# A change to a kernel

A Trainium2 kernel in raw Bass. Each change is traced through the code before it is run; then its result is given, and at the end why.

## The inputs

From the reference program:

~~~python
D_MODEL = 1024
BATCH = 1
SEQ = 1024
DEPTH = 1
DEC_BATCH = 8
DEC_SEQ = 1
PAST_LEN = 4096
PAGE_SIZE = 128
MLA_HEADS = 8
Q_LORA = 384
KV_LORA = 256
QK_NOPE = 64
QK_ROPE = 32
V_HEAD = 64
Q_BLOCK = 128
RET_HEADS = 4
RET_DK = 128
RET_DV = 256
RET_CHUNK = 128
PEER_HEADS = 8
N_KEYS = 128
N_EXPERTS = N_KEYS * N_KEYS
PEER_DQ = 256
PEER_TOPK = 16
PEER_BLOCK = 128
ROPE_BASE = 10000.0
EPS = 1e-6
IN_WIDTH = Q_LORA + KV_LORA + QK_ROPE + 2 * RET_HEADS * RET_DK + 2 * RET_HEADS * RET_DV + 2 * D_MODEL
kernel_name = 'hybrid_mla_retention_peer_step'
_drawn_inputs = setup_inputs
def setup_inputs(seed: int = 0) -> dict:
    key = jax.random.key(seed)
    ks = jax.random.split(key, 24)
    f32 = jnp.float32
    n_pages = PAST_LEN // PAGE_SIZE
    n_phys = (DEC_BATCH * n_pages * 5) // 4
    def nrm(k, shape, scale):
        return jax.random.normal(k, shape, f32) * scale
    def gain(k, shape):
        return 1.0 + 0.02 * jax.random.normal(k, shape, f32)
    page_table = jax.random.permutation(ks[5], n_phys)[: DEC_BATCH * n_pages].reshape(DEC_BATCH, n_pages).astype(jnp.int32)
    return {
        'x_prompt': nrm(ks[0], (BATCH, SEQ, D_MODEL), 1.0),
        'x_sample': nrm(ks[1], (DEC_BATCH, DEC_SEQ, D_MODEL), 1.0),
        'cache_ckv': nrm(ks[2], (DEPTH, n_phys, PAGE_SIZE, KV_LORA), 1.0),
        'cache_krope': nrm(ks[3], (DEPTH, n_phys, PAGE_SIZE, QK_ROPE), 1.0),
        'state_ret': nrm(ks[4], (DEPTH, DEC_BATCH, RET_HEADS, RET_DK, RET_DV), RET_DK ** -0.5),
        'page_table': page_table,
        'attn_norm_g': gain(ks[6], (DEPTH, D_MODEL)),
        'w_in': nrm(ks[7], (DEPTH, D_MODEL, IN_WIDTH), D_MODEL ** -0.5),
        'q_norm_g': gain(ks[8], (DEPTH, Q_LORA)),
        'w_uq': nrm(ks[9], (DEPTH, Q_LORA, MLA_HEADS * (QK_NOPE + QK_ROPE)), Q_LORA ** -0.5),
        'kv_norm_g': gain(ks[10], (DEPTH, KV_LORA)),
        'w_uk': nrm(ks[11], (DEPTH, KV_LORA, MLA_HEADS, QK_NOPE), KV_LORA ** -0.5),
        'w_uv': nrm(ks[12], (DEPTH, KV_LORA, MLA_HEADS, V_HEAD), KV_LORA ** -0.5),
        'ret_norm_g': gain(ks[13], (DEPTH, RET_HEADS * RET_DV)),
        'w_oa': nrm(ks[14], (DEPTH, MLA_HEADS * V_HEAD, D_MODEL), (MLA_HEADS * V_HEAD) ** -0.5),
        'w_ob': nrm(ks[15], (DEPTH, RET_HEADS * RET_DV, D_MODEL), (RET_HEADS * RET_DV) ** -0.5),
        'w_out': nrm(ks[16], (DEPTH, D_MODEL, D_MODEL), D_MODEL ** -0.5),
        'ffn_norm_g': gain(ks[17], (DEPTH, D_MODEL)),
        'peer_w_q': nrm(ks[18], (DEPTH, D_MODEL, PEER_HEADS * PEER_DQ), D_MODEL ** -0.5),
        'peer_sub_keys': nrm(ks[19], (DEPTH, 2, PEER_HEADS, N_KEYS, PEER_DQ // 2), (PEER_DQ // 2) ** -0.5),
        'peer_u': nrm(ks[20], (DEPTH, N_EXPERTS, D_MODEL), D_MODEL ** -0.5),
        'peer_v': nrm(ks[21], (DEPTH, N_EXPERTS, D_MODEL), PEER_HEADS ** -0.5),
        'final_norm_g': gain(ks[22], (D_MODEL,)),
    }
def setup_inputs(seed=0):
    import zlib
    import numpy as np
    out = dict(_drawn_inputs(seed))
    spreads = {}
    factors = {'cache_krope': 2.79,
     'q_norm_g': 8.0,
     'kv_norm_g': 2.738,
     'ret_norm_g': 10.425,
     'final_norm_g': 7.679,
     'ffn_norm_g': 4.343}
    for name, (base, spread) in spreads.items():
        noise = np.random.default_rng([zlib.crc32(name.encode()), seed]).standard_normal(out[name].shape)
        drawn = base * np.exp(spread * noise) if base else spread * noise
        out[name] = __import__('jax').numpy.asarray(drawn.astype(out[name].dtype))
    for name, factor in factors.items():
        out[name] = (out[name] * factor).astype(out[name].dtype)
    return out
~~~

## The kernel

This version passes the check below. Parts that the changes do not touch are left out, as marked.

~~~python
from contextlib import ExitStack
import numpy as np
import concourse.bass as bass
from concourse import mybir
ALU = mybir.AluOpType
ACT = mybir.ActivationFunctionType
F32 = mybir.dt.float32
I32 = mybir.dt.int32
U32 = mybir.dt.uint32
AX = mybir.AxisListType.X
ds = bass.ds
P = 128
EPS = 1e-6
ROPE_BASE = 10000.0
TOPK = 16
NEG = -1e30
GELU_C = float(np.sqrt(2.0 / np.pi))
GELU_A = 0.044715
RSQRT_MAGIC = 1597463007.0
class Signal:
    def __init__(self, sem, per):
        self.sem, self.per = sem, per
    def wait(self, eng, t, k=None):
        value = t * self.per + (self.per if k is None else k)
        if isinstance(value, int) and value <= 0:
            return
        eng.wait_ge(self.sem, value)
class Link:
    def __init__(self, sem):
        self.sem, self.k = sem, 0
    def __call__(self, eng, ins):
        ins.then_inc(self.sem, 1)
        self.k += 1
        eng.wait_ge(self.sem, self.k)
    def mark(self, ins):
        ins.then_inc(self.sem, 1)
        self.k += 1
    def join(self, eng):
        eng.wait_ge(self.sem, self.k)
class Jobs:
    def __init__(self, filled, drained, order, banks, blocks, before=None):
        self.filled, self.drained, self.banks, self.before, self.blocks = filled, drained, banks, before, blocks
        self.at, self.fills, self.total, fills = {}, {}, 0, 0
        for t, name, n in order:
            self.at[t, name], self.fills[t, name] = self.total, fills
            self.total += n
            fills += 0 if name in blocks else n
    def bank(self, t, name, i=0):
        return self.banks[(self.at[t, name] + i) % len(self.banks)]
    def may_fill(self, pe, t, name, i=0):
        j = self.at[t, name] + i
        if self.before is not None and j < len(self.banks):
            pe.wait_ge(self.before.drained, self.before.total)
        if j >= len(self.banks):
            pe.wait_ge(self.drained, j + 1 - len(self.banks))
    def wait_filled(self, eng, t, name, i=0):
        assert name not in self.blocks
        eng.wait_ge(self.filled, self.fills[t, name] + i + 1)
    def wait_drained(self, eng, t, name, i=0):
        if t >= 0:
            eng.wait_ge(self.drained, self.at[t, name] + i + 1)
def program(nc, a, out, const):
    _, SEQ, D = a["x_prompt"].shape
    NB = a["x_sample"].shape[0]
    _, NPHYS, PAGE, KVL = a["cache_ckv"].shape
    ROPE = a["cache_krope"].shape[3]
    _, _, RH, RDK, RDV = a["state_ret"].shape
    NPAGES = a["page_table"].shape[1]
    QL = a["q_norm_g"].shape[1]
    NH = a["w_uk"].shape[2]
    NOPE = a["w_uk"].shape[3]
    VH = a["w_uv"].shape[3]
    _, _, PH, NK, PD = a["peer_sub_keys"].shape
    assert PAGE == P and NK == P and PD == P and RDK == P and D == 1024 and NB == 8
    HD = NOPE + ROPE
    T = SEQ // P
    KC = D // P
    QC = QL // P
    SCALE = float(HD) ** -0.5
    O_CKV, O_KR = QL, QL + KVL
    O_RQ = O_KR + ROPE
    O_RV = O_RQ + 2 * RH * RDK
    O_RG = O_RV + RH * RDV
    O_GA = O_RG + RH * RDV
    RING = 8
    w_in, w_uq, w_oa, w_ob, w_out, w_q = (a[n][0] for n in ("w_in", "w_uq", "w_oa", "w_ob", "w_out", "peer_w_q"))
    BW = 512
    stream = [("linA", w_in, c, min(BW, O_RG - c)) for c in range(0, O_RG, BW)]
    NA = len(stream)
    stream += [("uq", w_uq, c, min(BW, NH * HD - c)) for c in range(0, NH * HD, BW)]
    NU = len(stream) - NA
# ... lines 92 to 97 left out
    WSLOTS = 4
    KPS = 2
# ... lines 100 to 109 left out
    def used_through(t, name, i):
        return sum(load_at[t, name, i])
    with ExitStack() as ctx:
        def sb(name, words, dt=F32):
            return ctx.enter_context(nc.sbuf_tensor(name, [P, words], dt))
        def sem(name):
            return ctx.enter_context(nc.semaphore(name))
        def signal(name, per=1):
            return Signal(sem(name), per)
        def grid(ap, n):
            return ap.rearrange("p (a b) -> p a b", a=n)
# ... lines 121 to 138 left out
        KV = sb("KV", max(NH * SEQ, NPAGES * KVL) + max(T * NH * VH, NPAGES * ROPE + 3072))
        VAT = max(NH * SEQ, NPAGES * KVL)
# ... lines 141 to 155 left out
        WK = sb("WK", max(4 * D, NPAGES * P) + 8)
# ... lines 157 to 189 left out
        def cut(words):
            cuts.append(cuts[-1] + words)
            assert cuts[-1] <= NH * P
            return qt[:, cuts[-2]:cuts[-1]]
# ... lines 194 to 211 left out
        PS = ctx.enter_context(nc.psum_tensor("PS", [P, 8 * 512], F32))
# ... lines 213 to 222 left out
        def prob_groups(t):
            return -(-(t + 1) // 4)
# ... lines 225 to 232 left out
        A = Jobs(sem("act_filled"), sem("act_drained"), a_order, bank[0:3], blocks)
        DJ = Jobs(sem("dve_filled"), sem("dve_drained"),
                 [(t, n, c) for t in range(T) for n, c in (("retA", 1), ("stateU", 1), ("score", NH), ("out", 2), ("pscore", 2))],
                 [PS[:, 4 * 512:6 * 512]], blocks)
        KJ = Jobs(sem("keys_filled"), sem("keys_drained"), [(0, "keys", 4)], bank[0:4], blocks)
# ... lines 238 to 240 left out
        AS = Jobs(sem("s_act_filled"), sem("s_act_drained"), [(0, n, c) for n, c in s_names], bank[0:2], blocks, A)
        DS = Jobs(sem("s_dve_filled"), sem("s_dve_drained"), [(0, "out", 2), (0, "pscore", 2)], [PS[:, 4 * 512:6 * 512]],
# ... lines 243 to 256 left out
        ret_squares = signal("ret_squares")
        ret_rstd = signal("ret_rstd")
        ret_normed = signal("ret_normed", RH)
        ret_gated = signal("ret_gated")
        merged = signal("merged")
        x2_normed = signal("x2_normed")
        q_rstd_in = signal("q_rstd_in")
        top_shifted = signal("top_shifted")
        top_exp = signal("top_exp")
        chosen = signal("chosen")
        committed = signal("committed")
        ckv_stored = sem("ckv_stored")
        fd = Link(sem("front_steps"))
        pdl = Link(sem("expert_steps"))
        gate_pool, gate_dve, gate_pe, gate_sp = (sem(f"{e}_passed") for e in ("pool", "dve", "pe", "sp"))
        row_in = [sem(f"row_arrived{i}") for i in range(RING)]
        u_used = signal("u_used", P)
        v_pe_used = signal("v_pe_used", P // SHARE)
        v_dve_used = signal("v_dve_used", P - P // SHARE)
        NPAIR = PH * TOPK
        STEPS = T * NPAIR + LAG
        turns = []
        for s in range(STEPS):
            turns += [("u", s)] if s < T * NPAIR else []
            turns += [("v", s - LAG)] if s >= LAG else []
        turn_of = {turn: i for i, turn in enumerate(turns)}
        def row_slot(kind, n):
            i = turn_of[kind, n] % RING
            return rows[:, i * D:(i + 1) * D]
        def wait_row(eng, kind, n):
            i = turn_of[kind, n]
            eng.wait_ge(row_in[i % RING], 16 * (i // RING + 1))
        def wait_row_free(eng, i):
            if i < RING:
                return
            kind, n = turns[i - RING]
            if kind == "u":
                eng.wait_ge(u_used.sem, n + 1)
            elif n % SHARE == SHARE - 1:
                eng.wait_ge(v_pe_used.sem, n // SHARE + 1)
            else:
                eng.wait_ge(v_dve_used.sem, n // SHARE + 1)
        gelu_in = signal("gelu_in", PH)
        coefs_ready = signal("coefs_ready", PH)
        diag_ready = signal("diag_ready", P // SHARE)
        gelu_tanh = signal("gelu_tanh", PH)
        sums_read = signal("sums_read", 2)
        y_ready = signal("y_ready")
        y_stored = sem("y_stored")
        state_out = sem("state_out")
        table_in = sem("table_in")
        s_state_in = signal("s_state_in", 16)
        s_state_new = signal("s_state_new")
        s_state_stored = signal("s_state_stored", 16)
        s_masked = signal("s_masked", 2)
        s_outer = signal("s_outer")
        s_oret = signal("s_oret")
        s_oret_added = signal("s_oret_added", 2)
        s_zero = sem("s_zero")
        s_ret_sum = sem("s_ret_sum")
        s_staged = signal("s_staged", 4)
        NCH = NPAGES // 4
# ... lines 319 to 343 left out
        def sp_blocks(sp, t, name):
            for i in range(count[name]):
                n0, k = load_at[t, name, i]
                for n in range(n0, n0 + k):
                    _, _, w, k0, kn, c, wd = loads[n]
                    if n >= WSLOTS:
                        sp.wait_ge(w_used, n + 1 - WSLOTS)
                    at = (n % WSLOTS) * KPS * BW
                    sp.dma_start(wbuf[:, at:at + kn * wd].rearrange("p (k c) -> p k c", k=kn),
                                 w[k0 * P:(k0 + kn) * P, c:c + wd].rearrange("(k p) c -> p k c", p=P)
                                 ).then_inc(w_in_s[n % WSLOTS], 16)
        def sp_rope(sp, t):
            q_roped.wait(sp, t - 1)
            sp.dma_start(ropeb[:, :], const["rope"][ds(t * P, P), :]).then_inc(rope_in.sem, 16)
        def sp_residual(sp, t):
            sp.wait_ge(y_stored, 16 * max(t - 1, 0))
            if t == T:
                sp.dma_start(xr[t % 2][0:NB, :], a["x_sample"].rearrange("b s d -> (b s) d")).then_inc(xr_in.sem, 16)
            else:
                sp.dma_start(xr[t % 2][:, :], a["x_prompt"][0][ds(t * P, P), :]).then_inc(xr_in.sem, 16)
        def sp_front(sp, t, sample=False):
            if not sample:
                committed.wait(sp, t - 1)
                sp.dma_start(maskb[:, 0:(t + 1) * P], const["mask"][:, (T - 1 - t) * P:T * P]).then_inc(mask_in.sem, 16)
# ... lines 368 to 383 left out
            for name in ("oa", "gate", "out", "wq"):
                sp_blocks(sp, t, name)
            if not sample:
                sp_rope(sp, t + 1)
                sp_blocks(sp, t + 1, "linA")
        def sp_store_y(sp, t, n=P):
            y_ready.wait(sp, t)
            dst = (out["y_p"][0][ds(t * P, P), :] if n == P else out["y_s"].rearrange("b s d -> (b s) d"))
            sp.dma_start(dst, xr[t % 2][0:n, :]).then_inc(y_stored, 16)
        def s_state_buf(b):
            return KV[:, VAT + NPAGES * ROPE:VAT + NPAGES * ROPE + RH * RDV]
        def sp_sample(sp):
            pv_done.wait(sp, T - 1)
            def load_state(b):
                sp.dma_start(s_state_buf(b).rearrange("p (h e) -> p h e", h=RH),
                             a["state_ret"][0][ds(b, 1)].rearrange("o h d e -> d (o h) e")).then_inc(s_state_in.sem, 16)
            def load_pages(b, c):
                numbers = [sp.value_load(pages_reg[0:1, ds(b * NPAGES + 4 * c + k, 1)], min_val=0, max_val=NPHYS - 1)
                           for k in range(4)]
                for k, page in enumerate(numbers):
                    p = 4 * c + k
                    sp.dma_start(KV[:, p * KVL:(p + 1) * KVL],
                                 a["cache_ckv"][0][ds(page, 1)].rearrange("o p c -> (o p) c")).then_inc(s_pages[c].sem, 16)
                    sp.dma_start(KV[:, VAT + p * ROPE:VAT + (p + 1) * ROPE],
                                 a["cache_krope"][0][ds(page, 1)].rearrange("o p c -> (o p) c")).then_inc(s_pages[c].sem, 16)
# ... lines 409 to 461 left out
        def pool_gathers(pool):
            for i, (kind, n) in enumerate(turns):
                t, m = divmod(n, NPAIR)
                if kind == "u" and m == 0:
                    chosen.wait(pool, t)
                wait_row_free(pool, i)
                pool.indirect_dma_start(row_slot(kind, n), None, a["peer_u" if kind == "u" else "peer_v"][0],
                                        bass.IndirectOffsetOnAxis(ap=pe_id[t % 2][:, m:m + 1], axis=0)
                                        ).then_inc(row_in[i % RING], 16)
        @block.gpsimd
        def _(pool):
            nc.gpsimd.memset(state[:, :], 0.0).then_inc(zeroed, 1)
            pool.wait_ge(keys_read, 1)
            pool_gathers(pool)
            pool.wait_ge(p_ids, 1)
            for table, places in ((a["peer_u"][0], p_u), (a["peer_v"][0], p_v)):
                for h in range(PH):
                    pool.indirect_dma_start(places[h], None, table, bass.IndirectOffsetOnAxis(ap=p_id[:, h:h + 1], axis=0)
                                            ).then_inc(p_u_in[h] if places is p_u else p_v_in, 16)
        checkpoints = []
        def beside(front, experts, pairs, turns_of_front=FRONT_YIELDS):
            names, done = [], 0
            for i, at_ in enumerate(front):
                upto = min(pairs, (i + 1) * pairs // turns_of_front)
                names.append((at_, upto - done))
                for _ in range(upto - done):
                    next(experts)
                done = upto
            assert len(names) == turns_of_front or pairs == 0, len(names)
            for _ in range(pairs - done):
                next(experts)
            checkpoints.append(names)
        DIAGS = D // P
        def diag(n):
            i = n // SHARE % DIAGS
            return diags[:, i * P:(i + 1) * P]
        def transposes(J, t, pe, name, i, chunks, n=P, m=P):
            J.may_fill(pe, t, name, i)
            b = J.bank(t, name, i)
            for k, src in enumerate(chunks):
                last = nc.tensor.transpose(b[0:m, k * n:(k + 1) * n], src, ident[0:n, 0:n])
            last.then_inc(J.filled, 1)
        def pe_block(pe, J, t, name, i, lhs, bnk=None):
            n0, slots = load_at[t, name, i]
            tj = 0 if t == T else t
            if bnk is None:
                J.may_fill(pe, tj, name, i)
                bnk = J.bank(tj, name, i)[:, 0:loads[n0][6]]
            for n in range(n0, n0 + slots):
                _, _, _, k0, kn, _, wd = loads[n]
                at = (n % WSLOTS) * KPS * BW
                pe.wait_ge(w_in_s[n % WSLOTS], 16 * (n // WSLOTS + 1))
                for j in range(kn):
                    last = nc.tensor.matmul(bnk, lhs[:, (k0 + j) * P:(k0 + j + 1) * P], wbuf[:, at + j * wd:at + (j + 1) * wd],
                                            start=(k0 + j == 0), stop=(n == n0 + slots - 1 and j == kn - 1))
                last.then_inc(w_used, 1)
                if slots == 4 and n == n0 + 1:
                    yield name
            yield name
        def pe_linA(pe, t):
            J, tj = (AS, 0) if t == T else (A, t)
            x_normed.wait(pe, t)
            for i in range(2):
                transposes(J, tj, pe, "xT", i, [xload[:, (4 * i + k) * P:(4 * i + k + 1) * P] for k in range(4)])
            yield "xT"
            J.wait_drained(pe, tj, "xT", 1)
            for i in range(NA):
                yield from pe_block(pe, J, t, "linA", i, xt)
        def pe_front(pe, t, sample=False):
            J, DD = (AS, DS) if sample else (A, DJ)
# ... lines 532 to 536 left out
            transposes(J, tj, pe, "rqT", 0, [rqk[:, h * P:(h + 1) * P] for h in range(RH)])
            if not sample:
                transposes(J, tj, pe, "rkT", 0, [rqk[:, (RH + h) * P:(RH + h + 1) * P] for h in range(RH)])
                J.wait_drained(pe, tj, "ckT")
# ... lines 541 to 595 left out
                def scores(h):
                    DD.may_fill(pe, tj, "score", h)
                    for i in range(0, (t + 1) * P, 512):
                        w = min(512, (t + 1) * P - i)
                        last = nc.tensor.matmul(DD.bank(tj, "score", h)[:, i:i + w], qt[0:HD, h * P:(h + 1) * P],
                                                key_t[0:HD, h, i:i + w], start=True, stop=True)
                    last.then_inc(DD.filled, 1)
# ... lines 603 to 722 left out
        def pe_sample_attention(pe):
            ktb = [KV[:, VAT + NPAGES * ROPE + i * 1536:VAT + NPAGES * ROPE + (i + 1) * 1536] for i in range(2)]
            def attend(b):
                s_staged.wait(pe, b)
                def turn(c):
                    s_pages[c].wait(pe, b)
                    for part in range(3):
                        s_kt_drained.wait(pe, b, 3 * c + part - 2)
                        w = P if part < 2 else ROPE
                        for k in range(4):
                            pg_ = 4 * c + k
                            src = KV[:, pg_ * KVL + part * P:pg_ * KVL + (part + 1) * P] if part < 2 else \
                                KV[:, VAT + pg_ * ROPE:VAT + (pg_ + 1) * ROPE]
                            last = nc.tensor.transpose(bank[part][0:w, k * P:(k + 1) * P], src, ident[:, :])
                        last.then_inc(s_kt_filled.sem, 1)
                def score(c):
                    s_kt_drained.wait(pe, b, 3 * c + 3)
                    s_sc_drained.wait(pe, b, c - 1)
                    if c == 0:
                        s_ot_drained.wait(pe, b, 0)
                    for part in range(3):
                        w = P if part < 2 else ROPE
                        last = nc.tensor.matmul(bank[4 + c % 2][0:NH, :], qs[0:w, part * NH:(part + 1) * NH],
                                                ktb[c % 2][0:w, part * 512:(part + 1) * 512], start=(part == 0), stop=(part == 2))
                    last.then_inc(s_sc_filled.sem, 1)
                turn(0)
                for c in range(NCH):
                    if c + 1 < NCH:
                        turn(c + 1)
                    score(c)
                    yield "page"
# ... lines 754 to 778 left out
                for c in range(2):
                    last = nc.tensor.transpose(bank[4][:, c * NH:(c + 1) * NH], o_lat[0:NH, c * P:(c + 1) * P],
                                               ident[0:NH, 0:NH])
                last.then_inc(s_ot_filled.sem, 1)
            for b in range(NB):
                yield from attend(b)
            s_ot_drained.wait(pe, NB - 1)
            for h in range(NH):
                for c in range(2):
                    last = nc.tensor.matmul(bank[6][0:NB, h * VH:(h + 1) * VH], ota[:, (c * NH + h) * NB:(c * NH + h + 1) * NB],
                                            uv[:, c * 512 + h * VH:c * 512 + (h + 1) * VH], start=(c == 0), stop=(c == 1))
            last.then_inc(s_ov_filled, 1)
        ukt = WK[:, 0:2 * NH * P]
        psq = rt
        def pe_experts(pe):
            for step in range(STEPS):
                n = step - LAG
                if n >= 0 and n % SHARE == SHARE - 1:
                    m = n % NPAIR
                    diag_ready.wait(pe, 0, n // SHARE + 1)
                    wait_row(pe, "v", n)
                    if m == SHARE - 1:
                        sums_read.wait(pe, n // NPAIR - 1)
                    for c in range(2):
                        last = nc.tensor.matmul(bank[3 + 4 * c], diag(n), row_slot("v", n)[:, c * 512:(c + 1) * 512],
                                                start=(m == SHARE - 1), stop=(m == NPAIR - 1))
                    last.then_inc(v_pe_used.sem, 1)
                if step % 2:
                    yield "rows"
        @block.tensor
        def _(pe):
            pe.wait_ge(const_in, 16 * CONST_LOADS)
            pe.wait_ge(setup_in, 16)
            for i in range(4):
                transposes(KJ, 0, pe, "keys", i, [rows[:, (4 * i + k) * P:(4 * i + k + 1) * P] for k in range(4)])
            pe.wait_ge(KJ.drained, 4)
            pe.sem_inc(keys_read, 1)
            for _ in pe_linA(pe, 0):
                pass
            experts = pe_experts(pe)
            beside(pe_front(pe, 0), experts, 0)
            for t in range(1, T):
                beside(pe_front(pe, t), experts, NPAIR // 2)
            beside(pe_front(pe, T, sample=True), experts, (NPAIR + LAG) // 2, SAMPLE_YIELDS)
            committed.wait(pe, T)
            pe.wait_ge(p_built, 2)
# ... lines 825 to 839 left out
        def act_block(act, J, t, tj, name, i, emit):
            if load_at[t, name, i][1] == 4:
                yield name
            act.wait_ge(w_used, used_through(t, name, i))
            emit(J.bank(tj, name, i)).then_inc(J.drained, 1)
            yield name
        def act_drain(act, J, tj, name, i, emit):
            J.wait_filled(act, tj, name, i)
            emit(J.bank(tj, name, i)).then_inc(J.drained, 1)
        copy = nc.scalar.copy
        def act_copy(dst, scale=1.0):
            return lambda b: nc.scalar.activation(dst, b, ACT.Copy, scale=scale)
        def act_gained(act, J, tj, name, i, dst, gain, count=4):
            J.wait_filled(act, tj, name, i)
            b = J.bank(tj, name, i)
            for k in range(count):
                g = count * i + k
                last = nc.scalar.activation(dst[:, g * P:(g + 1) * P], b[:, k * P:(k + 1) * P], ACT.Copy,
                                            scale=gain[:, g:g + 1])
            last.then_inc(J.drained, 1)
        def act_x_load(act, t):
            A.wait_drained(act, t - 1, "wq", 3)
            if t == T:
                act.wait_ge(s_zero, 1)
                act.dma_start(xload[0:NB, :], a["x_sample"].rearrange("b s d -> (b s) d")).then_inc(x_in.sem, 16)
            else:
                act.dma_start(xload, a["x_prompt"][0][ds(t * P, P), :]).then_inc(x_in.sem, 16)
        def act_linA(act, t):
            J, tj = (AS, 0) if t == T else (A, t)
            for i in range(2):
                act_gained(act, J, tj, "xT", i, xt, attn_gain_t)
            yield "xT"
            for i in range(NA):
                wd = stream[i][3]
                yield from act_block(act, J, t, tj, "linA", i,
                                     lambda b: nc.scalar.activation(z[:, i * BW:i * BW + wd], b[:, 0:wd], ACT.Copy))
        def act_front(act, t, sample=False):
            J = AS if sample else A
            tj = 0 if sample else t
            def gained(name, i, dst, gain, count=4):
                act_gained(act, J, tj, name, i, dst, gain, count)
            gained("qlT", 0, t2, q_gain_t, QC)
            act_drain(act, J, tj, "ckT", 0, lambda b: nc.scalar.activation(t2[:, 3 * P:5 * P], b[:, 0:2 * P], ACT.Copy))
            act_drain(act, J, tj, "rqT", 0, lambda b: nc.scalar.activation(rqt, b, ACT.Copy))
            if not sample:
                act_drain(act, J, tj, "rkT", 0, lambda b: nc.scalar.activation(rkt, b, ACT.Copy, scale=float(RDK) ** -0.5))
                act_drain(act, J, tj, "knat", 0, lambda b: nc.scalar.activation(
# ... lines 887 to 981 left out
            for i in range(4):
                act_drain(act, J, tj, "pqT", i, lambda b: nc.scalar.activation(WK[:, 4 * i * P:4 * (i + 1) * P], b, ACT.Copy))
            if not sample:
                act_x_load(act, t + 1)
            yield "pqT"
# ... lines 987 to 1013 left out
        def act_sample_attention(act):
# ... lines 1015 to 1017 left out
            def attend(b):
# ... lines 1019 to 1029 left out
                def keys(c):
                    for part in range(3):
                        w = P if part < 2 else ROPE
                        s_kt_filled.wait(act, b, 3 * c + part + 1)
                        if c >= 2 or part >= 0:
                            s_sc_filled.wait(act, b, c - 1)
                        nc.scalar.activation(ktb[c % 2][0:w, part * 512:(part + 1) * 512], bank[part][0:w, :],
                                             ACT.Copy).then_inc(s_kt_drained.sem, 1)
                def score(c):
                    s_sc_filled.wait(act, b, c + 1)
                    if c == 0:
                        s_pt_filled.wait(act, b, 0)
                    w = 512 if c < NCH else 1
                    nc.scalar.activation(WK[0:NH, c * 512:c * 512 + w], bank[4 + c % 2][0:NH, 0:w],
                                         ACT.Copy).then_inc(s_sc_drained.sem, 1)
# ... lines 1045 to 1068 left out
        V = nc.vector
        def rsqrt(dve, link, x, n, tmp):
            y, u = tmp[:, 0:n], tmp[:, n:2 * n]
            link(dve, V.tensor_scalar(y.bitcast(I32), x.bitcast(I32), -0.5, RSQRT_MAGIC, ALU.mult, ALU.add))
            for _ in range(3):
                link(dve, V.scalar_tensor_tensor(out=u, in0=y, scalar=-0.5, in1=y, op0=ALU.mult, op1=ALU.mult))
                link(dve, V.tensor_tensor(u, u, x, ALU.mult))
                link(dve, V.scalar_tensor_tensor(out=y, in0=u, scalar=1.5, in1=y, op0=ALU.add, op1=ALU.mult))
            return y
        def spread(ap, n, width):
            return ap.unsqueeze(2).broadcast_to([P, n, width])
        def over(ap, n, width):
            return ap.unsqueeze(1).broadcast_to([P, n, width])
        def rotate(dve, link, src, dst, tmp_a, tmp_b, n, half, cos, nsin, sin):
            a4 = tmp_a.rearrange("p (n c d) -> p n c d", n=n, c=2)
            b4 = tmp_b.rearrange("p (n c d) -> p n c d", n=n, c=2)
            link.mark(V.tensor_tensor(a4[:, :, 0, :], src[:, :, 0:half], over(cos, n, half), ALU.mult))
            link.mark(V.tensor_tensor(a4[:, :, 1, :], src[:, :, half:2 * half], over(cos, n, half), ALU.mult))
            link.mark(V.tensor_tensor(b4[:, :, 0, :], src[:, :, half:2 * half], over(nsin, n, half), ALU.mult))
            link(dve, V.tensor_tensor(b4[:, :, 1, :], src[:, :, 0:half], over(sin, n, half), ALU.mult))
            return V.tensor_tensor(dst, tmp_a.rearrange("p (n d) -> p n d", n=n), tmp_b.rearrange("p (n d) -> p n d", n=n), ALU.add)
# ... lines 1090 to 1092 left out
        def top16(dve, link, src, n, width, vals, idx):
            def every(f):
                for g in range(n):
                    link.mark(f(g, src[:, g * width:(g + 1) * width], slice(g * TOPK, g * TOPK + 8), slice(g * TOPK + 8, (g + 1) * TOPK)))
                link.join(dve)
            every(lambda g, s, lo, hi: V.max(vals[:, lo], s))
            yield "top"
            every(lambda g, s, lo, hi: V.max_index(idx[:, lo], vals[:, lo], s))
            yield "top"
            every(lambda g, s, lo, hi: V.match_replace(s, vals[:, lo], s, NEG))
            yield "top"
            every(lambda g, s, lo, hi: V.max(vals[:, hi], s))
            yield "top"
            every(lambda g, s, lo, hi: V.max_index(idx[:, hi], vals[:, hi], s))
            yield "top"
        def dve_x_norm(dve, t):
            link = fd
            x_in.wait(dve, t)
            link(dve, V.tensor_tensor_reduce(out=WK[:, 0:D], in0=xload, in1=xload, scale=1.0, scalar=0.0, op0=ALU.mult,
                                             op1=ALU.add, accum_out=stat[:, 0:1]))
            link(dve, V.tensor_scalar(stat[:, 0:1], stat[:, 0:1], 1.0 / D, EPS, ALU.mult, ALU.add))
            r = rsqrt(dve, link, stat[:, 0:1], 1, nr)
            V.tensor_scalar(xload, xload, r, None, ALU.mult).then_inc(x_normed.sem, 1)
        def dve_front(dve, t, sample=False):
            J, DD = (AS, DS) if sample else (A, DJ)
# ... lines 1118 to 1144 left out
            ret_roped.wait(dve, t)
            if not sample:
                V.tensor_tensor(kd.rearrange("p (h d) -> p h d", h=RH), rqk[:, RH * P:].rearrange("p (h d) -> p h d", h=RH),
                                spread(k_decay[:, :], RH, P), ALU.mult).then_inc(k_decayed.sem, 1)
# ... lines 1149 to 1187 left out
            yield "keys"
            if not sample:
                for h in range(NH):
                    DD.wait_filled(dve, tj, "score", h)
# ... lines 1192 to 1197 left out
                    V.tensor_tensor_reduce(out=sc[h % 2][:, 0:w], in0=DD.bank(tj, "score", h)[:, 0:w], in1=maskb[:, 0:w],
                                           scale=1.0, scalar=NEG * 2, op0=ALU.add, op1=ALU.max,
                                           accum_out=mx[:, h:h + 1]).then_inc(DD.drained, 1)
                    DD.wait_drained(dve, tj, "score", h)
# ... lines 1202 to 1254 left out
            for i, _ in enumerate(top16(dve, link, wide, 2 * PH, P, sv, si)):
                yield "top" if i < 2 else "linA"
                if i == 1:
                    if not sample:
                        dve_x_norm(dve, t + 1)
                    yield "xT"
# ... lines 1261 to 1307 left out
        def A_job_read(dve, t, h):
            A.wait_filled(dve, t, "probT", prob_groups(t) * (h + 1) - 1)
# ... lines 1310 to 1335 left out
        def q_kmb_free(dve):
            AS.wait_drained(dve, 0, "qrT")
        def dve_sample(dve):
            def one(b):
                for c in range(NCH + 1):
                    s_sc_drained.wait(dve, b, c + 1)
                    w = 512 if c < NCH else 1
                    V.tensor_reduce(nr[0:NH, c:c + 1], WK[0:NH, c * 512:c * 512 + w], AX, ALU.max).then_inc(s_max.sem, 1)
                    if c < NCH:
                        yield "page"
                s_max.wait(dve, b, NCH + 1)
                V.tensor_reduce(mx[0:NH, 0:1], nr[0:NH, 0:NCH + 1], AX, ALU.max).then_inc(s_max.sem, 1)
                s_max.wait(dve, b, NCH + 2)
                V.tensor_scalar(nmx[0:NH, 0:1], mx[0:NH, 0:1], -SCALE, None, ALU.mult).then_inc(s_max.sem, 1)
# ... lines 1350 to 1362 left out
        def dve_experts(dve):
            link = pdl
            for step in range(STEPS):
                if step < T * NPAIR:
                    g, k = divmod(step, TOPK)
                    wait_row(dve, "u", step)
                    row, at_ = row_slot("u", step), g % 2 * TOPK + k
                    V.tensor_tensor_reduce(out=row, in0=row, in1=px[:, :], scale=1.0, scalar=0.0, op0=ALU.mult,
                                           op1=ALU.add, accum_out=dots[:, at_:at_ + 1]).then_inc(u_used.sem, 1)
                    if k == TOPK - 1:
                        d = dots[:, g % 2 * TOPK:(g % 2 + 1) * TOPK]
                        u_used.wait(dve, 0, step + 1)
                        link(dve, V.tensor_tensor(ga_[:, :], d, d, ALU.mult))
                        link(dve, V.tensor_scalar(ga_[:, :], ga_[:, :], GELU_A, 1.0, ALU.mult, ALU.add))
                        V.tensor_tensor(ga_[:, :], ga_[:, :], d, ALU.mult).then_inc(gelu_in.sem, 1)
                if step % TOPK == 1 and TOPK < step <= T * NPAIR + 1:
                    g = step // TOPK - 1
                    t, h = divmod(g, PH)
                    d, c = (x[:, g % 2 * TOPK:(g % 2 + 1) * TOPK] for x in (dots, gcoef))
                    gelu_tanh.wait(dve, 0, g + 1)
                    link(dve, V.scalar_tensor_tensor(out=ga_[:, :], in0=gb_[:, :], scalar=1.0, in1=d, op0=ALU.add, op1=ALU.mult))
                    diag_ready.wait(dve, 0, (g - 1) * TOPK // SHARE)
                    v_dve_used.wait(dve, 0, (g - 1) * TOPK // SHARE)
                    V.scalar_tensor_tensor(out=c, in0=ga_[:, :], scalar=0.5, in1=pg[t % 2][:, h * TOPK:(h + 1) * TOPK],
                                           op0=ALU.mult, op1=ALU.mult).then_inc(coefs_ready.sem, 1)
                n = step - LAG
                if n >= 0 and n % SHARE != SHARE - 1:
                    g, k = divmod(n, TOPK)
                    y = xr[g // PH % 2]
                    coefs_ready.wait(dve, 0, g + 1)
                    wait_row(dve, "v", n)
                    v_dve_used.wait(dve, 0, n // SHARE)
                    V.scalar_tensor_tensor(out=y[:, :], in0=row_slot("v", n), scalar=gcoef[:, g % 2 * TOPK + k:g % 2 * TOPK + k + 1],
                                           in1=y[:, :], op0=ALU.mult, op1=ALU.add).then_inc(v_dve_used.sem, 1)
                if n >= 0 and n % NPAIR == NPAIR - 1 and n + 1 == T * NPAIR:
                    dve_finish(dve, n // NPAIR)
                if n >= NPAIR and n % NPAIR == 0:
                    dve_finish(dve, n // NPAIR - 1)
                if step % 2:
                    yield "rows"
        def dve_finish(dve, t):
            y = xr[t % 2]
            v_dve_used.wait(dve, t)
            v_pe_used.wait(dve, t)
            for c in range(2):
                h = slice(c * 512, (c + 1) * 512)
                pdl.mark(V.tensor_tensor(y[:, h], y[:, h], bank[3 + 4 * c], ALU.add))
            pdl.join(dve)
            for c in range(2):
                h = slice(c * 512, (c + 1) * 512)
                V.tensor_tensor_reduce(out=bank[3 + 4 * c], in0=y[:, h], in1=y[:, h], scale=1.0, scalar=0.0, op0=ALU.mult,
                                       op1=ALU.add, accum_out=fin[:, c:c + 1]).then_inc(sums_read.sem, 1)
            sums_read.wait(dve, t)
            dve_final_norm(dve, pdl, y, P)
        def dve_experts_sample(dve):
            link = pdl
            y = xr[T % 2]
            V.tensor_copy(p_owner.rearrange("p (b k) -> p b k", b=NB),
                          ident[0:NB, 0:NB].unsqueeze(2).broadcast_to([NB, NB, TOPK])).then_inc(p_built, 1)
            V.tensor_copy(p_rank.rearrange("p (b k) -> p b k", b=NB),
                          ident[0:TOPK, 0:TOPK].unsqueeze(1).broadcast_to([TOPK, NB, TOPK])).then_inc(p_built, 1)
# ... lines 1424 to 1454 left out
        def dve_final_norm(dve, link, y, n):
            link(dve, V.tensor_tensor(fin[0:n, 0:1], fin[0:n, 0:1], fin[0:n, 1:2], ALU.add))
            link(dve, V.tensor_scalar(fin[0:n, 0:1], fin[0:n, 0:1], 1.0 / D, EPS, ALU.mult, ALU.add))
            r = rsqrt(dve, link, fin[0:n, 0:1], 1, fin[0:n, 2:4])
            V.scalar_tensor_tensor(out=y[0:n, :], in0=y[0:n, :], scalar=r, in1=final_gain[0:n, :], op0=ALU.mult,
                                   op1=ALU.mult).then_inc(y_ready.sem, 1)
        def dve_commit(dve, t):
            x2_normed.wait(dve, t)
            u_used.wait(dve, t - 1)
            V.tensor_copy(px[:, :], xn2).then_inc(committed.sem, 1)
            committed.wait(dve, t)
        def act_experts(act):
            for step in range(STEPS):
                if step % TOPK == 0 and TOPK <= step <= T * NPAIR:
                    g = step // TOPK - 1
                    gelu_in.wait(act, 0, g + 1)
                    nc.scalar.activation(gb_[:, :], ga_[:, :], ACT.Tanh, scale=GELU_C).then_inc(gelu_tanh.sem, 1)
                n = step - LAG + 1
                if 0 <= n < T * NPAIR and n % SHARE == SHARE - 1:
                    g, k = divmod(n, TOPK)
                    coefs_ready.wait(act, 0, g + 1)
                    if n // SHARE + 1 > DIAGS:
                        act.wait_ge(v_pe_used.sem, n // SHARE + 1 - DIAGS)
                    nc.scalar.activation(diag(n), ident[:, :], ACT.Copy, scale=gcoef[:, g % 2 * TOPK + k:g % 2 * TOPK + k + 1]
                                         ).then_inc(diag_ready.sem, 1)
                if step % 2:
                    yield "rows"
        @block.scalar
        def _(act):
            act.wait_ge(const_in, 16 * CONST_LOADS)
            for i in range(4):
                KJ.wait_filled(act, 0, "keys", i)
                nc.scalar.activation(keys_t[:, 4 * i * P:4 * (i + 1) * P], KJ.bank(0, "keys", i), ACT.Copy).then_inc(KJ.drained, 1)
            for _ in act_linA(act, 0):
                pass
            experts = act_experts(act)
            beside(act_front(act, 0), experts, 0)
            for t in range(1, T):
                beside(act_front(act, t), experts, NPAIR // 2)
            beside(act_front(act, T, sample=True), experts, (NPAIR + LAG) // 2, SAMPLE_YIELDS)
            act.wait_ge(p_spread, 1)
            nc.scalar.activation(p_x[:, :], PS[:, 6 * 512:8 * 512], ACT.Copy).then_inc(p_rows_out, 1)
# ... lines 1497 to 1499 left out
        def _(dve):
# ... lines 1501 to 1503 left out
            beside(dve_front(dve, 0), experts, 0)
            dve_commit(dve, 0)
            for t in range(1, T):
                beside(dve_front(dve, t), experts, NPAIR // 2)
                dve_commit(dve, t)
            V.memset(oret, 0.0).then_inc(s_zero, 1)
            beside(dve_front(dve, T, sample=True), experts, (NPAIR + LAG) // 2, SAMPLE_YIELDS)
            dve_commit(dve, T)
            dve_experts_sample(dve)
        third = len(checkpoints) // 3
        assert checkpoints[:third] == checkpoints[third:2 * third] == checkpoints[2 * third:]
FRONT_YIELDS = 64
SAMPLE_YIELDS = 128
CORNER = ((0, 1, 16, 0), (1, 3, 8, 16), (4, 4, 4, 40), (8, 8, 1, 56))
NCAND = 64
LIN_A_YIELDS = ("xT",) + ("linA",) * 12
CONST_LOADS = 16
SHARE = 2
LAG = 20
_INS = ['x_prompt', 'x_sample', 'cache_ckv', 'cache_krope', 'state_ret', 'page_table', 'attn_norm_g', 'w_in', 'q_norm_g',
        'w_uq', 'kv_norm_g', 'w_uk', 'w_uv', 'ret_norm_g', 'w_oa', 'w_ob', 'w_out', 'ffn_norm_g', 'peer_w_q',
        'peer_sub_keys', 'peer_u', 'peer_v', 'final_norm_g']
def _constants(seq, past, rope, rdk, rh, nb):
    f = np.float32
    t = seq // P
    pos = np.concatenate([np.arange(seq), np.full(P, past)]).astype(f)
    def angles(d):
        inv = (f(ROPE_BASE) ** (-np.arange(0, d, 2, dtype=f) / f(d))).astype(f)
        ang = (pos[:, None] * inv[None, :]).astype(f).astype(np.float64)
        return [np.cos(ang), -np.sin(ang), np.sin(ang)]
    lg = np.log1p(-np.exp2(-5.0 - np.arange(rh, dtype=f)).astype(f)).astype(np.float64)
    i = np.arange(P)
    rel = i[None, :] - i[:, None]
    decay = np.where(rel[:, None, :] >= 0, np.exp(np.maximum(rel, 0)[:, None, :] * lg[None, :, None]), 0.0)
    q_decay = np.broadcast_to(np.exp((i[None, :] + 1.0) * lg[:, None])[None], (P, rh, P))
# ... lines 1539 to 1551 left out
def kernel(**inputs):
# ... lines 1553 to 1558 left out
    for name in _INS:
        x = _np.ascontiguousarray(inputs[name])
        arrays[f"in_{name}_dram"] = x
        args[name] = nc.dram_tensor(f"in_{name}_dram", x.shape, _mybir.dt.from_np(x.dtype), kind="ExternalInput").ap()
# ... lines 1563 to 1569 left out
    for name, x in tables.items():
        arrays[f"const_{name}_dram"] = x
        const[name] = nc.dram_tensor(f"const_{name}_dram", x.shape, _mybir.dt.from_np(x.dtype), kind="ExternalInput").ap()
# ... lines 1573 to 1575 left out
    out = {n: nc.dram_tensor(f"out_{n}_dram", s, _mybir.dt.from_np(_np.dtype("float32")), kind="ExternalOutput").ap()
# ... lines 1577 to 1581 left out
~~~

## The check

Each version is built for the chip and then run in the instruction-level simulator with its race detector on. The run must end, and the outputs must be finite and agree with the reference within bounds. A version can fail by a data race, a semaphore race, a deadlock, NaN or inf, wrong values, a read of memory that it has not written, or a refusal by the build. The simulator fills memory that was never written with NaN and refuses most reads of bytes that still belong to an earlier tile.

## Change 1, to the kernel above

~~~diff
--- before.py
+++ after.py
@@ -271,9 +271,16 @@
         gate_pool, gate_dve, gate_pe, gate_sp = (sem(f"{e}_passed") for e in ("pool", "dve", "pe", "sp"))
         row_in = [sem(f"row_arrived{i}") for i in range(RING)]
         u_used = signal("u_used", P)
-        v_pe_used = signal("v_pe_used", P // SHARE)
-        v_dve_used = signal("v_dve_used", P - P // SHARE)
+        v_pe_used = signal("v_pe_used")
+        v_dve_used = signal("v_dve_used")
         NPAIR = PH * TOPK
+        on_pe = []
+        for n in range(T * NPAIR):
+            turn = (n + LAG) % NPAIR // 2
+            busy = n + LAG < (T - 1) * NPAIR and any(a <= turn < b for a, b in VECTOR_TURNS)
+            on_pe.append(busy or n % 2 == 1)
+        pe_before = [sum(on_pe[:n]) for n in range(T * NPAIR + 1)]
+        dve_before = [n - pe_before[n] for n in range(T * NPAIR + 1)]
         STEPS = T * NPAIR + LAG
         turns = []
         for s in range(STEPS):
@@ -292,13 +299,13 @@
             kind, n = turns[i - RING]
             if kind == "u":
                 eng.wait_ge(u_used.sem, n + 1)
-            elif n % SHARE == SHARE - 1:
-                eng.wait_ge(v_pe_used.sem, n // SHARE + 1)
+            elif on_pe[n]:
+                eng.wait_ge(v_pe_used.sem, pe_before[n + 1])
             else:
-                eng.wait_ge(v_dve_used.sem, n // SHARE + 1)
+                eng.wait_ge(v_dve_used.sem, dve_before[n + 1])
         gelu_in = signal("gelu_in", PH)
         coefs_ready = signal("coefs_ready", PH)
-        diag_ready = signal("diag_ready", P // SHARE)
+        diag_ready = signal("diag_ready")
         gelu_tanh = signal("gelu_tanh", PH)
         sums_read = signal("sums_read", 2)
         y_ready = signal("y_ready")
@@ -493,7 +500,7 @@
             checkpoints.append(names)
         DIAGS = D // P
         def diag(n):
-            i = n // SHARE % DIAGS
+            i = pe_before[n] % DIAGS
             return diags[:, i * P:(i + 1) * P]
         def transposes(J, t, pe, name, i, chunks, n=P, m=P):
             J.may_fill(pe, t, name, i)
@@ -793,15 +800,16 @@
         def pe_experts(pe):
             for step in range(STEPS):
                 n = step - LAG
-                if n >= 0 and n % SHARE == SHARE - 1:
-                    m = n % NPAIR
-                    diag_ready.wait(pe, 0, n // SHARE + 1)
+                if n >= 0 and on_pe[n]:
+                    first = n - n % NPAIR
+                    start, stop = pe_before[n] == pe_before[first], pe_before[n + 1] == pe_before[first + NPAIR]
+                    diag_ready.wait(pe, 0, pe_before[n + 1])
                     wait_row(pe, "v", n)
-                    if m == SHARE - 1:
+                    if start:
                         sums_read.wait(pe, n // NPAIR - 1)
                     for c in range(2):
                         last = nc.tensor.matmul(bank[3 + 4 * c], diag(n), row_slot("v", n)[:, c * 512:(c + 1) * 512],
-                                                start=(m == SHARE - 1), stop=(m == NPAIR - 1))
+                                                start=start, stop=stop)
                     last.then_inc(v_pe_used.sem, 1)
                 if step % 2:
                     yield "rows"
@@ -1381,17 +1389,17 @@
                     d, c = (x[:, g % 2 * TOPK:(g % 2 + 1) * TOPK] for x in (dots, gcoef))
                     gelu_tanh.wait(dve, 0, g + 1)
                     link(dve, V.scalar_tensor_tensor(out=ga_[:, :], in0=gb_[:, :], scalar=1.0, in1=d, op0=ALU.add, op1=ALU.mult))
-                    diag_ready.wait(dve, 0, (g - 1) * TOPK // SHARE)
-                    v_dve_used.wait(dve, 0, (g - 1) * TOPK // SHARE)
+                    diag_ready.wait(dve, 0, pe_before[(g - 1) * TOPK])
+                    v_dve_used.wait(dve, 0, dve_before[(g - 1) * TOPK])
                     V.scalar_tensor_tensor(out=c, in0=ga_[:, :], scalar=0.5, in1=pg[t % 2][:, h * TOPK:(h + 1) * TOPK],
                                            op0=ALU.mult, op1=ALU.mult).then_inc(coefs_ready.sem, 1)
                 n = step - LAG
-                if n >= 0 and n % SHARE != SHARE - 1:
+                if n >= 0 and not on_pe[n]:
                     g, k = divmod(n, TOPK)
                     y = xr[g // PH % 2]
                     coefs_ready.wait(dve, 0, g + 1)
                     wait_row(dve, "v", n)
-                    v_dve_used.wait(dve, 0, n // SHARE)
+                    v_dve_used.wait(dve, 0, dve_before[n])
                     V.scalar_tensor_tensor(out=y[:, :], in0=row_slot("v", n), scalar=gcoef[:, g % 2 * TOPK + k:g % 2 * TOPK + k + 1],
                                            in1=y[:, :], op0=ALU.mult, op1=ALU.add).then_inc(v_dve_used.sem, 1)
                 if n >= 0 and n % NPAIR == NPAIR - 1 and n + 1 == T * NPAIR:
@@ -1402,8 +1410,8 @@
                     yield "rows"
         def dve_finish(dve, t):
             y = xr[t % 2]
-            v_dve_used.wait(dve, t)
-            v_pe_used.wait(dve, t)
+            v_dve_used.wait(dve, 0, dve_before[(t + 1) * NPAIR])
+            v_pe_used.wait(dve, 0, pe_before[(t + 1) * NPAIR])
             for c in range(2):
                 h = slice(c * 512, (c + 1) * 512)
                 pdl.mark(V.tensor_tensor(y[:, h], y[:, h], bank[3 + 4 * c], ALU.add))
@@ -1470,11 +1478,11 @@
                     gelu_in.wait(act, 0, g + 1)
                     nc.scalar.activation(gb_[:, :], ga_[:, :], ACT.Tanh, scale=GELU_C).then_inc(gelu_tanh.sem, 1)
                 n = step - LAG + 1
-                if 0 <= n < T * NPAIR and n % SHARE == SHARE - 1:
+                if 0 <= n < T * NPAIR and on_pe[n]:
                     g, k = divmod(n, TOPK)
                     coefs_ready.wait(act, 0, g + 1)
-                    if n // SHARE + 1 > DIAGS:
-                        act.wait_ge(v_pe_used.sem, n // SHARE + 1 - DIAGS)
+                    if pe_before[n + 1] > DIAGS:
+                        act.wait_ge(v_pe_used.sem, pe_before[n + 1] - DIAGS)
                     nc.scalar.activation(diag(n), ident[:, :], ACT.Copy, scale=gcoef[:, g % 2 * TOPK + k:g % 2 * TOPK + k + 1]
                                          ).then_inc(diag_ready.sem, 1)
                 if step % 2:
@@ -1518,7 +1526,7 @@
 NCAND = 64
 LIN_A_YIELDS = ("xT",) + ("linA",) * 12
 CONST_LOADS = 16
-SHARE = 2
+VECTOR_TURNS = ((0, 7), (47, 51), (63, 64))
 LAG = 20
 _INS = ['x_prompt', 'x_sample', 'cache_ckv', 'cache_krope', 'state_ret', 'page_table', 'attn_norm_g', 'w_in', 'q_norm_g',
         'w_uq', 'kv_norm_g', 'w_uk', 'w_uv', 'ret_norm_g', 'w_oa', 'w_ob', 'w_out', 'ffn_norm_g', 'peer_w_q',
~~~

### Trace

1. The diff by hunk, with no judgement.
   - Hunk 1: `v_pe_used` and `v_dve_used` become per-1 signals. New lists are `on_pe`, `pe_before` and `dve_before`.
   - Hunk 2: `wait_row_free` takes its counts from the prefix lists, and `diag_ready` becomes per-1.
   - Hunk 3: `diag(n)` takes its slot from `pe_before[n] % DIAGS`, in the buffer `diags`.
   - Hunk 4: `pe_experts` uses `on_pe[n]` and computes `start` and `stop` for `bank[3]` and `bank[7]`.
   - Hunk 5: in `dve_experts`, the two waits that guard `gcoef` and the share of v rows on the vector engine change.
   - Hunk 6: `dve_finish` waits on prefix counts.
   - Hunk 7: `act_experts` selects by `on_pe` and throttles by `pe_before[n + 1]`.
   - Hunk 8: `SHARE` is removed and `VECTOR_TURNS` is added.

2. Sizes. SEQ 1024 gives T = 8. NPAIR = 8 * 16 = 128 and STEPS = 1024 + 20 = 1044. `on_pe` has 1024 entries, and both prefix lists have 1025, indices 0 to 1024. Every odd n is on the PE. An even n is added when n + 20 < 896 and its turn lies in 0..6, 47..50 or 63. For n + 20 in 20..127 that adds turns 47..50 and 63, which is 5 entries. Each of the six following periods adds 12, or 72. So 77 even pairs move, and pe_before[1024] = 512 + 77 = 589 and dve_before[1024] = 435.

3. Do the names resolve? `VECTOR_TURNS` is a module name read when `program` runs. The `a, b` in the generator belong to that generator, so the argument `a` is not overwritten. No printed line still reads `SHARE`; lines left out cannot be checked for it.

4. Does `wait_row_free` match the increments? For a v row on the PE it waits `pe_before[n + 1]`, the number of PE pairs up to and including n, and `pe_experts` increments `v_pe_used` once per such pair. For n = 1, pe_before[2] = 1. For n = 0, dve_before[1] = 1. Both name that row's own release.

5. Is a diagonal overwritten while the PE still reads it? The k-th PE pair uses slot (k - 1) % 8. ACT waits for `pe_before[n + 1] - DIAGS`. For the ninth pair that is 1, the release of the first user of slot 0. PE completes matmuls in program order, so the count names the right pair. This closes.

6. Are accumulation groups started and stopped once each? For t = 0 the first PE pair is n = 1: pe_before[1] = 0 = pe_before[0], so `start` is true. For t = 1, n = 128 has turn (148 % 128) // 2 = 10, which is not busy, so n = 129 starts and waits `sums_read.wait(pe, 0)`. The last, n = 127, is odd, and pe_before[128] equals pe_before[0 + 128], so `stop` holds. Each group clears its bank with its first matmul, which fits what the Trainium skill states under "PSUM — Partial Sum Buffer" for an accumulation chain.

7. Does `dve_finish` wait for everything? For t = 0 it asks `dve_before[128]` and `pe_before[128]`, all pairs of the block. By the time it is called, at n = 128, the DVE has issued all its block 0 pairs and PE needs nothing further from DVE for them, since all the block's coefficients were issued earlier. No cycle there.

8. Now the `gcoef` guard, with real numbers. The enclosing condition is `if step % TOPK == 1 and TOPK < step <= T * NPAIR + 1:`. The first step that satisfies it is 17, and `g = step // TOPK - 1` = 0. The line is then
   `diag_ready.wait(dve, 0, pe_before[(g - 1) * TOPK])`.
   With g = 0 the subscript is (0 - 1) * 16 = -16. The old line used the number itself: -16 // 2 = -8, and `Signal.wait` returns on `isinstance(value, int) and value <= 0`. The new line uses -16 as a list index. Python counts it from the end: 1025 - 16 = 1009.

9. What value is that? pe_before[1009] counts odd n below 1009, which is 504, plus all 77 moved even pairs, since they satisfy n < 876. That is 581. So `Signal.wait` computes 0 * 1 + 581 and emits `wait_ge(diag_ready, 581)`. The next line gives dve_before[1009] = 1009 - 581 = 428, so `wait_ge(v_dve_used, 428)`. No index error is raised, since -16 is a legal index.

10. Can anything raise `diag_ready` to 581 at that point? The increment is `.then_inc(diag_ready.sem, 1)` in `act_experts`, after `coefs_ready.wait(act, 0, g + 1)`. The first such pair is n = 1 (n = 0 has turn 10 and is even), reached at step 20, with g = 0, so it asks `coefs_ready` >= 1. The increment of `coefs_ready` is on the `scalar_tensor_tensor` right behind the wait for 581 on the vector queue. Hence DVE waits on ACT's diagonals, and ACT's diagonals wait on DVE's first coefficients.

11. Could the second wait be met in its place? `v_dve_used` is raised only by DVE's own v pairs, the first at step 20, later on the same queue than step 17. A wait for 428 there would block by itself, even if the first were met.

12. Is step 17 surely reached? `beside(dve_front(dve, 0), experts, 0)` runs no expert step, but t = 1 runs NPAIR // 2 = 64 yields, two steps each, so steps 0 to 127 are issued beside block 1. Step 17 falls in the ninth yield. In `dve_experts` the waits on other engines before it are rows from `pool_gathers` and `gelu_tanh` >= 1; ACT's tanh at step 16 needs only `gelu_in`, which DVE raises at step 15. The u-row gathers advance with `u_used`; the v gather for n = 0 first appears at step 20. So step 17 is reached and its wait is issued.

13. Later trips. For g = 1 the index is 0, so both waits vanish. For g = 2 it is 16 and asks for pe_before[16] = 8, the diagonals of group 0, made before step 49. For g = 63 it is 992, a proper prefix. Only g = 0 goes wrong, but it comes first.

14. Weighing. The slots, releases, group flags and finish counts fit the uneven split. The one fault is the subscript -16 at step 17: DVE stops on `diag_ready` >= 581 while ACT's diagonals need `coefs_ready` >= 1. It does not depend on the schedule, and it precedes every v pair, so no race or wrong value in the new sharing would be met earlier. The forecast is a deadlock.

Verdict before the run: it deadlocks (chance of passing: 2 in 100).

### Result

The version deadlocked.

~~~text
DeadlockException: Deadlock detected!
simulate(): machine quiescent with 21 timeline(s) still parked — deadlock:
  core 0 I-12226: parked on SemWait { wait: SyncWait { sync_type: semaphore, id: 115, ant_name: Some("dve_drained"), wait_mode: sem_ge_imm, wait_value: Some(19), wait_reg: None }, receive_overhead_ns: 29 }
  core 0 I-21423: parked on SemWait { wait: SyncWait { sync_type: semaphore, id: 130, ant_name: Some("max_ready"), wait_mode: sem_ge_imm, wait_value: Some(11), wait_reg: None }, receive_overhead_ns: 8 }
[cut]
~~~

## Trying a fix

Step 8 found it: subscript -16 parks DVE at step 17. The printed `dve_drained` >= 19 is block 1's score index 2, which DVE never drains; `max_ready` >= 11 likely matches. The cut message omits 581. Both prefix subscripts need clamping at zero; no other printed one goes negative.

~~~diff
--- before.py
+++ after.py
@@ -1390,6 +1390,6 @@
                     gelu_tanh.wait(dve, 0, g + 1)
                     link(dve, V.scalar_tensor_tensor(out=ga_[:, :], in0=gb_[:, :], scalar=1.0, in1=d, op0=ALU.add, op1=ALU.mult))
-                    diag_ready.wait(dve, 0, pe_before[(g - 1) * TOPK])
-                    v_dve_used.wait(dve, 0, dve_before[(g - 1) * TOPK])
+                    diag_ready.wait(dve, 0, pe_before[max(g - 1, 0) * TOPK])
+                    v_dve_used.wait(dve, 0, dve_before[max(g - 1, 0) * TOPK])
                     V.scalar_tensor_tensor(out=c, in0=ga_[:, :], scalar=0.5, in1=pg[t % 2][:, h * TOPK:(h + 1) * TOPK],
                                            op0=ALU.mult, op1=ALU.mult).then_inc(coefs_ready.sem, 1)
~~~

At g = 0 both subscripts become 0, the counts are 0 and `Signal.wait` returns; from g = 1 nothing changes, and g = 2 still guards the reused half of `gcoef`. No space or increment is added. The remaining risk is the uneven sharing that the deadlock hid, chiefly a left-out wait that still relies on the old multipliers of `v_pe_used`, `v_dve_used` or `diag_ready`. The printed counts agree, so a pass is likely. Chance of passing: 87 in 100.

The patched version passed the check.

The pass confirms that clamping the subscript ends the deadlock and that no second fault stood behind it in the simulator; the patched version was not run on a chip. It is a cure: group 0 overwrites no earlier `gcoef`, so no needed wait is lost, and the uneven split is kept whole. Reading `max_ready` as a match rested on left-out lines, and the run does not test it.

## Why change 1 failed

A list takes a negative subscript from its end, so a count looked up at "no earlier group" becomes a late, large one. The old line passed (0 - 1) * 16 // 2 = -8, which `Signal.wait` drops through `value <= 0`. A chip would also hang, since these waits are in the program; the Trainium skill, in "Debugging Trainium Hangs", lists an unsatisfiable set of semaphore waits as a cause.

The trace in hindsight. Steps 8 to 10 decided it and hold on a recount: 5 + 72 = 77 moved pairs, 589 and 435 in all, 581 and 428 at entry 1009, step 17 in the ninth yield of block 1. The parked `diag_ready` wait is not among the printed lines of the message, so the exact pair rests on the code. Whether ACT got as far as the `coefs_ready` wait of step 14 is not shown either: that wait is in its eleventh yield, and the lines that wait on `max_ready` are left out. In both cases `diag_ready` stays below 581. In step 6, what the first matmul of a group clears is the bank's written-bits, not its data. The patched version passing settles the doubts on slots, group flags, release counts and finish counts in the simulator, and also step 3's open point: no left-out line that runs still needs `SHARE`.

To carry over. When a computed wait count is replaced by a lookup in a prefix list, evaluate the subscript on the first trip: a negative number that the wait helper used to drop becomes a valid Python index near the list's end.
